# A change to a kernel

A Trainium2 kernel in Tile. Each change is traced through the code before it is run; then its result is given, and at the end why.

## The inputs

From the reference program:

~~~python
D_MODEL = 1024
BATCH = 1
SEQ = 256
DEPTH = 2
CHUNK = 64
N_MEM = 256
ROPE_THETA = 10000.0
LN_EPS = 1e-5
POOL_GROUPS = 4
POOL_GROUP_DIM = 128
POOL_WINDOWS = (2, 4, 8, 16)
POOL_WIDTH = POOL_GROUPS * POOL_GROUP_DIM
ATT_HEADS = 8
ATT_HEAD_DIM = 64
ATT_WIDTH = ATT_HEADS * ATT_HEAD_DIM
IDX_HEADS = 8
IDX_HEAD_DIM = 64
TOPK_MAX = 256
Q_BLOCK = 128
MEM_HEADS = 4
MEM_HEAD_DIM = 128
MEM_WIDTH = MEM_HEADS * MEM_HEAD_DIM
N_BRANCH = 3
BRANCH_WIDTH = 512
IN_WIDTHS = (POOL_WIDTH, ATT_WIDTH, ATT_WIDTH, ATT_WIDTH, IDX_HEADS * IDX_HEAD_DIM,
             IDX_HEAD_DIM, IDX_HEADS, MEM_WIDTH, N_BRANCH * D_MODEL)
D_IN = sum(IN_WIDTHS)
N_EXPERTS = 16
N_GROUPS = 4
EXPERTS_PER_GROUP = N_EXPERTS // N_GROUPS
TOP_K_EXPERTS = 2
GROUP_SCORE_TOPK = 2
D_EXPERT = 512
MOE_BLOCK = 128
DN_ALPHA = (2 * DEPTH) ** 0.25
DN_BETA = (8 * DEPTH) ** -0.25
kernel_name = 'hybrid_pool_dsa_mem_moe_deepnorm'
_drawn_inputs = setup_inputs
def setup_inputs(seed: int = 0) -> dict:
    key = jax.random.key(seed)
    ks = jax.random.split(key, 20)
    f32 = jnp.float32
    nrm = lambda k, shape, scale: jax.random.normal(k, shape, f32) * scale
    return {
        'x': nrm(ks[0], (BATCH, SEQ, D_MODEL), 1.0),
        'mem': nrm(ks[1], (BATCH, N_MEM, D_MODEL), 1.0),
        'positions': jnp.broadcast_to(jnp.arange(SEQ, dtype=jnp.int32)[None], (BATCH, SEQ)),
        'w_in': nrm(ks[2], (DEPTH, D_MODEL, D_IN), D_MODEL ** -0.5),
        'b_in': nrm(ks[3], (DEPTH, D_IN), 0.02),
        'pool_w': nrm(ks[4], (DEPTH, POOL_GROUPS, POOL_GROUP_DIM, POOL_GROUP_DIM), POOL_GROUP_DIM ** -0.5),
        'pool_scale': 1.0 + nrm(ks[5], (DEPTH, POOL_WIDTH), 0.02),
        'w_mem_kv': nrm(ks[6], (DEPTH, D_MODEL, 2 * MEM_WIDTH), D_MODEL ** -0.5),
        'w_br': nrm(ks[7], (DEPTH, N_BRANCH, BRANCH_WIDTH, D_MODEL), DN_BETA * BRANCH_WIDTH ** -0.5),
        'w_out': nrm(ks[8], (DEPTH, D_MODEL, D_MODEL), DN_BETA * D_MODEL ** -0.5),
        'ln1_g': 1.0 + nrm(ks[9], (DEPTH, D_MODEL), 0.02),
        'ln1_b': nrm(ks[10], (DEPTH, D_MODEL), 0.02),
        'w_router': nrm(ks[11], (D_MODEL, N_EXPERTS), D_MODEL ** -0.5),
        'router_bias': nrm(ks[12], (N_EXPERTS,), 0.01),
        'w1': nrm(ks[13], (DEPTH, N_EXPERTS, D_MODEL, D_EXPERT), D_MODEL ** -0.5),
        'w3': nrm(ks[14], (DEPTH, N_EXPERTS, D_MODEL, D_EXPERT), D_MODEL ** -0.5),
        'w2': nrm(ks[15], (DEPTH, N_EXPERTS, D_EXPERT, D_MODEL), DN_BETA * D_EXPERT ** -0.5),
        'ln2_g': 1.0 + nrm(ks[16], (DEPTH, D_MODEL), 0.02),
        'ln2_b': nrm(ks[17], (DEPTH, D_MODEL), 0.02),
    }
def setup_inputs(seed=0):
    import zlib
    import numpy as np
    out = dict(_drawn_inputs(seed))
    spreads = {}
    factors = {'b_in': 3.962, 'pool_scale': 6.046}
    for name, (base, spread) in spreads.items():
        noise = np.random.default_rng([zlib.crc32(name.encode()), seed]).standard_normal(out[name].shape)
        drawn = base * np.exp(spread * noise) if base else spread * noise
        out[name] = __import__('jax').numpy.asarray(drawn.astype(out[name].dtype))
    for name, factor in factors.items():
        out[name] = (out[name] * factor).astype(out[name].dtype)
    return out
~~~

## The kernel

This version passes the check below. Parts that the changes do not touch are left out, as marked.

~~~python
import math
from contextlib import ExitStack
import numpy as np
import concourse.bacc as _bacc
import concourse.bass as bass
import concourse.tile as tile
from concourse import mybir
from concourse.bass_utils import run_bass_kernel_spmd
F32 = mybir.dt.float32
F32R = mybir.dt.float32r
BF = mybir.dt.bfloat16
I32 = mybir.dt.int32
U32 = mybir.dt.uint32
AF = mybir.ActivationFunctionType
OP = mybir.AluOpType
AX = mybir.AxisListType
PSUM = bass.MemoryType.PSUM
D = 1024
T = 256
NL = 2
NE = 16
CAP = 64
ALPHA = float((2 * NL) ** 0.25)
# ... lines 24 to 36 left out
class Clock:
    WAIT = 0.15
    SAME = {"P": 0.0, "V": 0.12, "A": 0.12, "G": 0.12}
    def __init__(self):
        self.c = {e: 0.0 for e in "PVAG"}
        self.w, self.r, self.banks, self.psum = {}, {}, {}, set()
# ... lines 43 to 48 left out
    def _size(a):
        n = 1
        for _, c in a.ap[1:]:
# ... lines 52 to 58 left out
    def alloc(self, tag, bufs, t):
        b = self.banks.setdefault(tag, [None] * bufs)
# ... lines 61 to 66 left out
    def bank(self, tag, k):
        b = self.banks.get(tag)
        if b is None:
            return 0.0
        bufs = {"pj": 2, "at": 4, "tr": 2}[tag]
        return max(self.r.get(b[len(b) - bufs + i], 0.0) for i in range(k))
# ... lines 73 to 118 left out
def body(tc, out, xT, xtok, memT, pos, cst, par, lay, pw, vb, lnr, wi, wik, wm, wb, wo, w1, w3, w2):
# ... lines 120 to 122 left out
    V, S, G, PE = (Engine(e, k, clk) for e, k in ((nc.vector, "V"), (nc.scalar, "A"), (nc.gpsimd, "G"), (nc.tensor, "P")))
    ctx.enter_context(tc.manual_schedule())
    cp = ctx.enter_context(tc.tile_pool(name="cp", bufs=1))
    slots = ctx.enter_context(tc.tile_pool(name="slots", bufs=1))
    sm = ctx.enter_context(tc.tile_pool(name="sm", bufs=2))
    ps = ctx.enter_context(tc.tile_pool(name="ps", bufs=2, space=PSUM))
    def pj(name):
        return clk.alloc("pj", 2, ps.tile([128, 512], F32, name=name, tag="pj", bufs=2))
    def at(name):
# ... lines 132 to 138 stand in the diff
    live = {}
    nxt = [0]
    limit = [0]
    def take(name, shape, dt=F32):
        assert fl_, (name, sorted(held))
        h = fl_.pop(0)
        held[name] = h
        return slots.tile(shape, dt, name=name, tag=h)
    def again(slot, name, shape, dt=F32):
        return slots.tile(shape, dt, name=name, tag=held[slot])
    def pump():
        while nxt[0] < len(stream) and fl_ and len(live) < limit[0]:
            key, shape, src = stream[nxt[0]]
            t = take("ck_" + "_".join(map(str, key)), shape)
            if key == (NL - 1, "w2", NE // 2 - 1, 3):
# ... lines 154 to 159 left out
    def free(*names):
        for n in names:
            fl_.append(held.pop(n))
        pump()
    def ring(n):
        limit[0] = n
        pump()
    def get(*key):
        return live[key]
    def done(*key):
        live.pop(key)
        free("ck_" + "_".join(map(str, key)))
    def done_as(name, *key):
        live.pop(key)
        held[name] = held.pop("ck_" + "_".join(map(str, key)))
    def plan(l):
# ... lines 176 to 180 left out
        for nm in order:
# ... lines 182 to 198 left out
        for j in range(NE // 2):
            for nm, w, c in (("w1", w1, 512), ("w3", w3, 512), ("w2", w2, 1024 if j < NE // 2 - 1 else 256)):
                for q in range(4):
                    add((nm, j, q), w[l, j, :, 2048 * q:2048 * q + 2048], c)
    for l in range(NL):
# ... lines 204 to 210 stand in the diff
    half = cp.tile([128, 2], F32, name="half")
    gs8 = cp.tile([128, 2, 8], F32, name="gs8")
    Z = {}
    def bc1(a, n):
        return a.rearrange("p (o k) -> p o k", o=1).broadcast_to([128, n, a.shape[-1]])
    def bcl(a, n):
        return a.rearrange("p (k o) -> p k o", o=1).broadcast_to([128, a.shape[-1], n])
# ... lines 218 to 245 left out
    def rdy(*aps, bank=None, n=1, e="P"):
        return True, lambda: (all(clk.when(a, e) <= clk.now(e) + (e != "P") * TOL for a in aps)
                              and (bank is None or clk.bank(bank, n) + clk.WAIT <= clk.now(e)))
# ... lines 249 to 276 left out
    def split_x(raw, nm):
        hi = take(nm + "_h", [128, 8, 256], F32R)
        lo = take(nm + "_l", [128, 8, 256], F32R)
        for q in range(4):
            qs = slice(2 * q, 2 * q + 2)
# ... lines 282 to 286 left out
    def split(view, a, b):
        t = again(f"sp{nsplit[0] % 3}", "wsp", [128, 2, 1024], F32R)
# ... lines 289 to 292 left out
        fast = clk.c["G"] + 2.3 < clk.c["P"] + GLIM and clk.c["V"] > clk.c["P"] + VLIM
        (G if fast else V).tensor_tensor(lo, view, hi.bitcast(F32), op=OP.subtract)
        return hi, lo
    def mm3(p, ah, al, bh, bl, first, last):
        PE.matmul(p, ah, bh, start=first, stop=False)
        PE.matmul(p, ah, bl, start=False, stop=False)
        PE.matmul(p, al, bh, start=False, stop=last)
        nmm[0] += 1
        if not last and nmm[0] % POLL == 0:
            run_chains()
    def unit_cm(l, nm, i, c, x, evac, m=128, last=False):
        ck = get(l, nm, i)
        def fn(h, lo):
            p = pj(nm)[0:m, 0:256]
# ... lines 307 to 310 left out
        if last:
            done(l, nm, i)
    def units_cm4(l, nm, x, evac, which=(0, 1)):
        for i in which:
            for c in range(2):
# ... lines 316 to 319 left out
                unit_cm(l, nm, i, c, x, ev, last=c == 1)
    def units_tm(l, nm, x, evac):
        for hf in range(2):
            ck = get(l, nm, hf)
            box = []
# ... lines 325 to 331 stand in the diff
                            xs = slice(i * 128, (i + 1) * 128)
                            mm3(box[i][:, 0:256], x[0][:, k, xs], x[1][:, k, xs], h[:, kk], lo[:, kk], k == 0, k == 7)
                    if u == 1:
                        for i in range(2):
                            evac(i, hf, box[i][:, 0:256])
                        if hf == 1:
                            flags[nm] = 1
                unit(ck[:, 4 * u:4 * u + 4, :], 4, 256, fn)
            done(l, nm, hf)
# ... lines 341 to 347 left out
    def rotate(t, s, nb):
        G.tensor_tensor(s, s, bc1(Z["sin"], nb), op=OP.mult)
        V.tensor_tensor(t, t, bc1(Z["cos"], nb), op=OP.mult)
        yield rdy(s, e="V")
        V.tensor_tensor(t, t, s, op=OP.add)
    def rstd_of(mv, meanwhile=None):
# ... lines 354 to 357 left out
        G.tensor_tensor(y, ve, half[:, 0:2], op=OP.pow)
# ... lines 359 to 361 left out
        V.tensor_tensor(z, y, y, op=OP.mult)
        V.tensor_tensor(z, z, ve, op=OP.mult)
        V.scalar_tensor_tensor(y, z, 1.5, y, op0=OP.add, op1=OP.mult)
        return y
    def load_gb(l, w):
        gb = take("gb", [128, 2, D])
        o = (l * 4 + w) * D
        nc.gpsimd.dma_start(gb, bass.AP(tensor=lnr.tensor, offset=lnr.offset + o, ap=[[0, 128], [D, 2], [1, D]]))
        return gb
    def row_pairs(nm, lhs, rhs, i):
        K = 128 * (i + 1)
        done_ = {}
        def box(h):
            if h % 4 == 0:
                for d in range(2):
                    done_[h + d] = at(nm).rearrange("p (a k) -> p a k", k=256)
                for hh in range(h, h + 4):
                    r = slice((hh % 2) * 64, (hh % 2) * 64 + 64)
                    PE.matmul(done_[h + hh % 2][:, (hh - h) // 2, 0:K], lhs[r, hh // 2, i * 128:(i + 1) * 128], rhs(r, hh),
                              start=True, stop=True)
            return done_[h]
        return box
    def spread(l, w, hf, bank):
        p = bank("ln")
        for kk in range(4):
            PE.transpose(p[:, kk * 128:(kk + 1) * 128], ln_col(l, w, 4 * hf + kk).broadcast_to([128, 128]), ident)
        return p
    def warm(n):
        p = at("warm")
        for i in range(n):
            PE.matmul(p.rearrange("p (a b) -> p a b", b=128)[:, 0:2], ones, bc1(ones, 2), start=True, stop=True)
    def rope_tables(l):
        a2, a3 = Z["aux2"], Z["aux3"]
# ... lines 395 to 408 left out
        for _ in range(3):
# ... lines 410 to 432 left out
    def begin_layer(l):
        if l:
            for i in range(3):
                held[f"sp{i}"] = fl_.pop(0)
        return {"mkv": take("mkv", [128, 2, 4, 256])}
# ... lines 438 to 443 stand in the diff
    ck = take("ck_" + "_".join(map(str, key)), shape)
    for hf in range(2):
        ks = slice(4 * hf, 4 * hf + 4)
        nc.sync.dma_start(xraw[:, ks], xv[:, ks])
        nc.sync.dma_start(ck[:, ks], src[:, ks])
    live[key] = ck
    nxt[0] = 1
    nc.sync.dma_start(P, par)
    ring(2)
# ... lines 453 to 458 left out
    nc.sync.dma_start(Z["aux2"][:, 1536:1536 + L_N], lay)
    rc = cp.tile([128, 2], F32, name="rc")
    nc.sync.dma_start(rc, cst[:, C_SGN:C_SGN + 2])
    nc.sync.dma_start(C, cst)
    ring(3)
    memraw = take("memraw", [128, 8, 256])
    nc.sync.dma_start(memraw, memT.rearrange("p (k t) -> p k t", t=T))
    ring(8)
    G.memset(ones, 1.0)
    G.memset(half, -0.5)
    G.memset(gs8, -3.0e38)
    x0 = [take("x_" + a, [128, 8, 256], F32R) for a in "hl"]
    w0 = again("sp0", "wsp", [128, 2, 8, 128], F32R)
    nsplit[0] = 1
    for hf in range(2):
        for q in range(2 * hf, 2 * hf + 2):
            qs = slice(2 * q, 2 * q + 2)
            S.copy(x0[0][:, qs], xraw[:, qs])
            V.tensor_tensor(x0[1][:, qs], xraw[:, qs], x0[0][:, qs].bitcast(F32), op=OP.subtract)
        ks = slice(4 * hf, 4 * hf + 4)
# ... lines 479 to 481 left out
    free("xraw")
    first = [(w0[:, 0], w0[:, 1])]
    def load_layer(l, rope):
# ... lines 485 to 487 left out
        if l:
            yield flag("x")
            nc.gpsimd.dma_start(Z["aux2"][:, 1536:1536 + L_N], lay)
# ... lines 491 to 493 left out
        if l == 0:
            nc.gpsimd.dma_start(xt, xtok.rearrange("p (i d) -> p i d", d=D))
            V.tensor_copy(tri, Z["aux2"][:, 1536 + L_TRI:1536 + L_TRI + 128])
# ... lines 497 to 499 left out
    for l in range(NL):
        E = ahead
        def mem_units():
# ... lines 503 to 507 left out
            units_tm(l, "mv", mem, lambda i, hf, p: S.copy(mvv[:, i, hf * 256:(hf + 1) * 256], p))
# ... lines 509 to 516 left out
        ring(9 - l)
        aux, aux2, aux3 = Z["aux"], Z["aux2"], Z["aux3"]
        vbt = aux[:, 1024:1536]
        iqs = take("iqs", [128, 2, 4, 256])
        us = take("us", [128, 2, 4, 256])
        iq, u = iqs[:, 0], us[:, 0]
        ikw = aux3[0:72, 512:768]
        relb = [aux3[:, 768 + 512 * i:1280 + 512 * i] for i in range(2)] + [aux2[:, 512 * i:512 * i + 512] for i in range(3)]
# ... lines 525 to 527 left out
        def c_index():
# ... lines 529 to 537 left out
            yield rdy(ikw, bank="tr")
            p = tr("iwt")
            for i in range(2):
                PE.transpose(p[:, i * 8:(i + 1) * 8], ikw[64:72, i * 128:(i + 1) * 128], ident[64:72, 64:72])
# ... lines 542 to 547 left out
            for i in range(2):
                K = 128 * (i + 1)
                sc = bmask[i]
                box = row_pairs("idx", iq, lambda r, hh: ik[r, 0:K], i)
                for h in (0, 1, 4, 5):
                    if h % 4 == 0:
                        yield rdy(iq, ik, bank="at", n=2)
                    p = box(h)
# ... lines 556 to 577 left out
        def c_rot():
            yield flag("q")
            free("mem_h", "mem_l")
# ... lines 581 to 590 left out
        def c_att():
            yield flag("idx", "rot", "v")
            free("iqs")
            dsa, pp, pT = E["dsa"], E["pp"], E["pT"]
            for i in range(2):
                K = 128 * (i + 1)
                nk = i + 1
                mx = sm.tile([128, 8], F32, name="mx", tag="mx")
                nm = sm.tile([128, 8], F32, name="nm", tag="nm")
                su = sm.tile([128, 8], F32, name="su", tag="su")
                box = row_pairs("s", q, lambda r, hh: k_[r, hh // 2, 0:K], i)
                for h in (0, 1, 4, 5):
                    if h % 4 == 0:
                        yield rdy(q, k_, bank="at", n=2)
                    p = box(h)
# ... lines 606 to 626 left out
                for h in range(0, 8, nh_):
                    yield rdy(pp[:, h:h + nh_], bank="tr")
                    p = tr("ptr")
                    for a in range(nh_):
                        for b in range(nk):
                            o = (a * nk + b) * 128
                            PE.transpose(p[:, o:o + 128], pp[:, h + a, b * 128:(b + 1) * 128], ident)
                    yield rdy(p, e="A")
                    S.copy(pTv[:, h:h + nh_].rearrange("p h b t -> p (h b t)"), p)
                for hp in range(4):
                    yield rdy(pTv[:, 2 * hp:2 * hp + 2], bank="tr")
                    p = tr("av")
                    for b in range(nk):
                        for a in range(2):
                            h = 2 * hp + a
                            PE.matmul(p[a * 64:a * 64 + 64, 0:128], vv[:, b, h * 64:(h + 1) * 64], pTv[:, h, b],
                                      start=b == 0, stop=b == nk - 1)
                    ts_ = slice(i * 128, (i + 1) * 128)
# ... lines 645 to 648 left out
            free("qk", "pp", "pT")
            flags["att"] = 1
        def c_mem():
# ... lines 652 to 654 left out
            memo = take("memo", [128, 2, 4, 256], F32R)
            E["memo"] = memo
            mp = take("mp", [128, 2, 1024])
# ... lines 658 to 660 left out
            for i in range(2):
                ts_ = slice(i * 128, (i + 1) * 128)
# ... lines 663 to 665 left out
                for h2 in range(2):
                    yield rdy(mq, mk, bank="at")
                    p = at("ms").rearrange("p (a k) -> p a k", k=256)
                    for a in range(2):
                        h = 2 * h2 + a
                        PE.matmul(p[:, a], mq[:, h, ts_], mk[:, h], start=True, stop=True)
                    hs = slice(2 * h2, 2 * h2 + 2)
# ... lines 673 to 684 left out
                for h in range(0, 4, 2):
                    yield rdy(pp[:, h:h + 2], bank="tr")
                    p = tr("mtr")
                    for a in range(2):
                        for b in range(2):
                            o = (2 * a + b) * 128
                            PE.transpose(p[:, o:o + 128], pp[:, h + a, b * 128:(b + 1) * 128], ident)
                    yield rdy(p, e="A")
                    S.copy(pTv[:, h:h + 2].rearrange("p h b t -> p (h b t)"), p)
                for h in range(4):
                    yield rdy(pTv[:, h], bank="tr")
# ... lines 696 to 740 left out
        def c_router():
            o = P_LN + l * 32
            yield flag("q", "tri")
            t = aux2[:, 1536 + L_TRI:1536 + L_TRI + 128].rearrange("p (k e) -> p k e", e=16)
            ws = aux2[:, 1984:2016]
            G.tensor_tensor(t, wrg, bcl(P[:, o + 8:o + 16], 16), op=OP.mult)
            G.tensor_tensor(wrg, wrg, bcl(P[:, o:o + 8], 16), op=OP.mult)
# ... lines 748 to 750 left out
            yield rdy(ws, bank="tr")
            p = tr("wc")
            PE.matmul(p[:, 0:32], aux2[:, 1536 + L_ONE:1536 + L_ONE + 128], ws, start=True, stop=True)
# ... lines 754 to 763 left out
        unit_cm(l, "ikw", 0, 0, x, ev, m=72, last=True)
        if l == 0:
            E["mem"] = split_x(memraw, "mem")
            free("memraw")
            mem_units()
        qk = take("qk", [128, 2, 4, 256])
        vm = take("vm", [128, 2, 4, 256])
# ... lines 771 to 773 left out
        ring(3)
        units_cm4(l, "k", x, ev_bias(k_, B_K))
        units_tm(l, "v", x, lambda i, hf, p: V.tensor_tensor(
            vv[:, i, hf * 256:(hf + 1) * 256], p, vbt[:, hf * 256:(hf + 1) * 256], op=OP.add))
        E["dsa"] = take("dsa", [128, 2, 4, 256], F32R)
        E["pp"] = take("pp", [128, 8, 256])
        E["pT"] = take("pT", [128, 2048])
# ... lines 781 to 787 left out
        def c_sig():
# ... lines 789 to 800 left out
            ring(10)
        chain(c_sig())
        for cp_ in range(4):
            for n in range(3):
                for c in range(2):
                    b = 3 * (2 * cp_ + c) + n
                    if b // 8 not in gt:
                        gt[b // 8] = take(f"g{b // 8}", [128, 8, 256])
# ... lines 809 to 813 left out
                    unit_cm(l, "g", 4 * n + cp_, c, x, ev, last=c == 1)
        settle()
        mg = []
        def begin_wb():
            free("x_h", "x_l", "aux", "aux3")
            mg.append(take("mg_0", [128, 2, 4, 256], F32R))
            ring(13)
        brs = (E["pl"], E["dsa"], E["memo"])
        for c in range(8):
            ck = get(l, "wb", c)
            box = {}
            def wb_mm(h, lo, n, k0):
                p = (pj("wb") if n < 2 else tr("wb"))[:, 0:256]
# ... lines 827 to 829 left out
            def fa(h, lo, c=c, box=box):
                if c == 0:
                    begin_wb()
                if c == 4:
                    mg.append(take("mg_1", [128, 2, 4, 256], F32R))
                    ring(13)
                m, m2, m3 = (aux2[:, 768 * (c % 2) + 256 * a:768 * (c % 2) + 256 * a + 256] for a in range(3))
                box["m3"] = m3
                box["m"], box["m2"] = m, m2
# ... lines 839 to 842 left out
                (V if c == 7 else G).tensor_tensor(m, m, m2, op=OP.add)
            def fb(h, lo, c=c, box=box):
                m = box["m"]
                m3 = box["m3"]
                p = wb_mm(h, lo, 2, 0)
                V.tensor_tensor(m3, p, gate(2, c), op=OP.mult)
                if c in (2, 5):
                    if c == 5:
                        ring(14)
                    free(f"g{c // 3}")
# ... lines 853 to 864 left out
        def router(g):
            def go():
                nT = aux2[:, 512 * (g % 3):512 * (g % 3) + 512].rearrange("p (k t) -> p k t", t=256)
                if g < 3:
                    yield rdy(xt[:, :, g * 256:(g + 1) * 256], bank="tr")
                p = tr("xtr")
                for i in range(2):
                    for kk in range(2):
                        k = 2 * g + kk
                        PE.transpose(p[:, kk * 256 + i * 128:kk * 256 + (i + 1) * 128],
                                     xt[:, i, k * 128:(k + 1) * 128], ident)
# ... lines 876 to 880 left out
                if not lg:
                    lg.extend(pj("rt")[:, 0:16] for _ in range(2))
                for k in (2 * g, 2 * g + 1):
                    for i in range(2):
                        PE.matmul(lg[i], nT[:, k - 2 * g, i * 128:(i + 1) * 128], wrg[:, k], start=k == 0, stop=k == 7)
            return go()
        for g, kq in ((0, 0), (1, 0), (0, 1), (1, 1), (2, 0), (2, 1), (3, 0), (3, 1)):
            ck = get(l, "wo", g)
            def fo(h, lo, g=g, kq=kq):
                if (g, kq) == (0, 0):
                    run_deferred()
                    free("g2", "dsa", "memo", "pl")
                    ring(18)
                if kq == 0:
                    po[g] = [at("wo") for _ in range(2)]
                for i in range(2):
                    p = po[g][i][:, 0:256]
                    for kk in range(4):
                        k = 4 * kq + kk
                        ts_ = slice(i * 128, (i + 1) * 128)
                        mm3(p, mg[kq][:, 0, kk, ts_], mg[kq][:, 1, kk, ts_], h[:, kk], lo[:, kk], k == 0, k == 7)
                    if kq == 1:
                        xs = xt[:, i, g * 256:(g + 1) * 256]
                        V.scalar_tensor_tensor(xs, xs, ALPHA, p, op0=OP.mult, op1=OP.add)
                        V.bn_stats(st[:, i, g], xs)
# ... lines 906 to 912 left out
        free("sp0", "sp1", "sp2", "mg_0", "mg_1")
        ring(20)
# ... lines 915 to 918 left out
        nm = sm.tile([128, 2], F32, name="nmean", tag="mnm")
# ... lines 920 to 926 left out
        nh = [take("nh_h", [128, 2, D], F32R), take("nh_l", [128, 2, D], F32R)]
# ... lines 928 to 933 left out
        V.tensor_tensor(nb, nm, y, op=OP.mult)
        S.activation(sco, lt, AF.Sigmoid)
        for i, h in ((0, 0), (1, 0), (0, 1), (1, 1)):
            cs = slice(h * 512, (h + 1) * 512)
            for dst in (nh[0], xt) if h == 0 else (nh[0],):
                S.activation(dst[:, i, cs], xt[:, i, cs], AF.Identity, bias=nb[:, i:i + 1], scale=y[:, i:i + 1])
            if h == 0:
                G.tensor_tensor(nh[1][:, i, cs], xt[:, i, cs], nh[0][:, i, cs].bitcast(F32), op=OP.subtract)
# ... lines 942 to 962 left out
        V.tensor_tensor(ne, bc1(C[:, C_I4:C_I4 + 4], 2), ix[:, :, 0:1].broadcast_to([128, 2, 4]), op=OP.not_equal)
# ... lines 964 to 973 left out
        V.tensor_scalar(mb, val, float(np.float32(2.0e38)), None, op0=OP.is_equal)
        rk = tr("rk")
        PE.matmul(rk[:, 0:16], tri, mb[:, 0], start=True, stop=True)
        PE.matmul(rk[:, 16:32], ones, mb[:, 0], start=True, stop=False)
        PE.matmul(rk[:, 16:32], tri, mb[:, 1], start=False, stop=True)
        PE.matmul(rk[:, 32:48], ones, mb[:, 0], start=True, stop=False)
        PE.matmul(rk[:, 32:48], ones, mb[:, 1], start=False, stop=True)
# ... lines 981 to 983 left out
        XG = [take("xg", [128, 8, 256])]
        gsl = rt([128, 8], "gsl")
        Gt = rt([128, 2, 16], "Gt")
        Go = rt([128, 2, 16], "Go")
        fl = rt([1, 1], "fl", I32)
        PT, PQ = {}, {}
        ppt = [sm.tile([128, 2, 256], F32R, name="Pq", tag="pq", bufs=1)]
        def slot():
            ppt.append(ppt.pop(0))
            return ppt[-1]
        def onehot(qd):
            Pq = PQ[qd] = slot()
# ... lines 996 to 1008 stand in the diff
                                  start=i == 0 and hl == 0, stop=i == 1 and hl == 1)
                if (c < 4 if qd == 0 else c % 2 == 0):
                    S.activation(xg[:, c], o, AF.Identity, bias=ln_col(l, 1, c), scale=ln_col(l, 0, c))
                else:
                    V.tensor_scalar(xg[:, c], o, ln_col(l, 0, c), ln_col(l, 1, c), op0=OP.mult, op1=OP.add)
        def gates_moe():
# ... lines 1015 to 1019 left out
            V.tensor_tensor(Gt, tmp, bcl(ws, 16), op=OP.mult)
            V.scalar_tensor_tensor(Go, rkv[:, 0:2], float(CAP), Gt, op0=OP.is_ge, op1=OP.mult)
            cm = rt([128, 1], "cm")
            V.tensor_reduce(cm, rkv[:, 2], axis=AX.X, op=OP.max)
# ... lines 1024 to 1030 stand in the diff
                              start=i == 0, stop=i == 1)
            for jj in range(2):
                j = 2 * qd + jj
                V.tensor_copy(gsl[0:64, j:j + 1], p[0:64, jj * 16 + 2 * j:jj * 16 + 2 * j + 1])
# ... lines 1035 to 1041 stand in the diff
                                 Pq[:, i, jj * 128:(jj + 1) * 128].bitcast(F32), ident)
# ... lines 1043 to 1049 stand in the diff
                for k in range(8):
                    p = tr("oxt")
                    for i in range(2):
                        PE.matmul(p[:, i * 128:(i + 1) * 128], nh[0][:, i, k * 128:(k + 1) * 128].bitcast(F32),
                                  ident, start=True, stop=False)
                        PE.matmul(p[:, i * 128:(i + 1) * 128], nh[1][:, i, k * 128:(k + 1) * 128].bitcast(F32),
# ... lines 1056 to 1062 stand in the diff
                        j, a = e // 2, e % 2
                        for i, w in enumerate((w1, w3)):
                            nc.gpsimd.dma_start(wt[:, i].rearrange("p (q k) c -> p q k c", k=2),
                                              w[l, j].rearrange("p (q e k c) -> p q e k c", q=4, e=2, k=2)[:, :, a, :, fs])
                        ph = [tr("oh1"), tr("oh3")]
                        for w in range(2):
                            for k in range(8):
                                PE.matmul(ph[w][:, 0:256], wt[:, w, k], xo[:, k], start=k == 0, stop=k == 7)
                        w2t = again("hs", "w2t", [128, 1280])
# ... lines 1072 to 1077 stand in the diff
                            parts = [(0, 2048 * (f // 2) + 1024 * a + 512 * (f % 2), 512)]
                            if l + 1 < NL:
                                parts += [(256 * q, 2048 * q + 1024 * a + 256 * f, 256) for q in (2, 3)]
                            else:
                                parts += [(512, 4096 + 1024 * a + 256 * f, 256)]
                                parts += [(768 + 128 * n, 6144 + 1024 * n + 512 * a + 128 * f, 128) for n in range(2)]
                        for d, o, n in parts:
# ... lines 1085 to 1112 stand in the diff
                V.scalar_tensor_tensor(yt[:, 1, a:b], p, gsl[:, j:j + 1], yt[:, 0, a:b].bitcast(F32),
                                       op0=OP.mult, op1=OP.subtract)
        def stats(a, b):
            for q in range(a // 256, b // 256):
                for i in range(2):
                    V.bn_stats(st2[:, i, q], xt[:, i, q * 256:q * 256 + 256])
        def early_mem(j):
            return j == NE // 2 - 1 and l + 1 < NL
        onehot(0)
# ... lines 1122 to 1129 stand in the diff
            qd, jj = j // 2, j % 2
            if early_mem(j):
                ring(8)
# ... lines 1133 to 1148 stand in the diff
                    mk_units(l + 1, mem_hl, ahead["mkv"], (0,))
                for q in range(4):
                    for kk in range(2):
                        k = 2 * q + kk
                        for a in range(2):
                            o = jj * 128 + a * 64
                            PE.matmul(p[a * 64:(a + 1) * 64], XG[0][:, k, o:o + 64], get(l, nm, j, q)[:, 2 * a + kk],
                                      start=k == 0, stop=k == 7)
                    if j == 0 and nm == "w1" and q == 3:
                        done_as("hs", l, nm, j, q)
                    else:
                        done(l, nm, j, q)
# ... lines 1161 to 1167 stand in the diff
                if nm == "w1":
                    hs = again("hs", "hs", [128, 2, 512])
# ... lines 1170 to 1197 stand in the diff
                free("xg")
                if early:
                    begin_aux()
                    rope = rope_tables(l + 1)
# ... lines 1202 to 1210 stand in the diff
            if not early:
                rest()
            hT = hid.rearrange("p (f s) -> p f s", s=128)
            if j == NE // 2 - 1:
                y7 = take("yt7", [128, 2, D], F32 if tail else F32R)
            if j == 0:
                ring(NH if l + 1 == NL else NH - 5)
            if j < NE // 2 - 1:
                yp = [pj("y"), pj("y")]
                for f in range(4):
                    for hf in range(2):
                        for a in range(2):
                            PE.matmul(yp[hf][a * 64:(a + 1) * 64], hT[:, f, a * 64:(a + 1) * 64],
                                      get(l, "w2", j, f)[:, a, hf * 512:(hf + 1) * 512], start=f == 0, stop=f == 3)
                    if j == 0 and f == 3:
                        done_as("yt", l, "w2", j, f)
# ... lines 1227 to 1232 stand in the diff
                if j == 0:
# ... lines 1234 to 1241 stand in the diff
                    for w in range(2):
                        for hf in range(2):
                            S.copy(gb[:, w, hf * 512:hf * 512 + 512], spread(l, 2 + w, hf, tr))
# ... lines 1245 to 1251 stand in the diff
                        w = get(l, "w2", j, q)
                        if n == 0:
                            w = w[:, 4 * a + 2 * (f % 2):4 * a + 2 * (f % 2) + 2].rearrange("p k c -> p (k c)")
                        elif hi_ - lo_ == 128:
                            w = w[:, 4 * (n - 2) + 2 * a + f // 2, 128 * (f % 2):128 * (f % 2) + 128]
                        else:
                            w = w[:, 4 * a + f]
                        PE.matmul(p[a * 64:(a + 1) * 64], hT[:, f, a * 64:(a + 1) * 64], w, start=f == 0, stop=f == 3)
                    if f % 2 == 1 and n == 0 or f == 3 and n and hi_ % 256 == 0:
# ... lines 1261 to 1277 stand in the diff
            y2 = rstd_of(mv2)
            V.scalar_tensor_tensor(nb2, mv2[:, :, 0], -1.0, y2, op0=OP.mult, op1=OP.mult)
            return y2
# ... lines 1281 to 1288 stand in the diff
                y2 = finish_stats()
                yield rdy(y2)
                V.tensor_scalar(xt[:, 0], xt[:, 0], mv2[:, 0, 0:1], y2[:, 0:1], op0=OP.subtract, op1=OP.mult)
                S.activation(xt[:, 1], xt[:, 1], AF.Identity, bias=nb2[:, 1:2], scale=y2[:, 1:2])
                xr = take("xraw", [128, 8, 256])
                hi = take("x_h", [128, 8, 256], F32R)
                lo = take("x_l", [128, 8, 256], F32R)
                def parts(k):
                    qs = slice(k - 1, k + 1)
                    S.copy(hi[:, qs], xr[:, qs])
                    V.tensor_tensor(lo[:, qs], xr[:, qs], hi[:, qs].bitcast(F32), op=OP.subtract)
                for k2 in range(4):
                    yield rdy(xt, bank="at")
                    p = at("xtr").rearrange("p (k t) -> p k t", t=256)
                    for kk in range(2):
                        for i in range(2):
                            k = 2 * k2 + kk
                            PE.transpose(p[:, kk, i * 128:(i + 1) * 128], xt[:, i, k * 128:(k + 1) * 128], ident)
# ... lines 1307 to 1313 left out
                free("xraw")
                flags["x"] = 1
                for i in range(2):
                    for o, op in ((0, OP.mult), (1, OP.add)):
                        yield True, lambda t=clk.c["P"] + 9.0: clk.c["P"] >= t
                        G.tensor_tensor(xt[:, i], xt[:, i], gb[:, o], op=op)
# ... lines 1320 to 1327 stand in the diff
                return xt[:, i, hf * 512:hf * 512 + 512], gb[:, 0, hf * 512:hf * 512 + 512], gb[:, 1, hf * 512:hf * 512 + 512]
            def store(i, hf):
                nc.sync.dma_start(out[0, i * 128:(i + 1) * 128, hf * 512:(hf + 1) * 512], block(i, hf)[0])
            for i, hf in ((1, 0), (0, 1), (1, 1)):
                xs = block(i, hf)[0]
                S.activation(xs, xs, AF.Identity, bias=nb2[:, i:i + 1], scale=y2[:, i:i + 1])
            for i, hf, e in ((0, 0, None), (1, 0, G), (0, 1, V), (1, 1, V)):
                xs, g_, b_ = block(i, hf)
                if e is None:
                    V.scalar_tensor_tensor(xs, xs, mv2[:, i, 0:1], g_, op0=OP.subtract, op1=OP.mult)
                    V.scalar_tensor_tensor(xs, xs, y2[:, i:i + 1], b_, op0=OP.mult, op1=OP.add)
                else:
                    e.tensor_tensor(xs, xs, g_, op=OP.mult)
                    e.tensor_tensor(xs, xs, b_, op=OP.add)
            for i, hf in ((0, 0), (0, 1), (1, 0), (1, 1)):
                store(i, hf)
# ... lines 1344 to 1366 left out
def kernel(x, mem, positions, w_in, b_in, pool_w, pool_scale, w_mem_kv, w_br, w_out, ln1_g, ln1_b,
           w_router, router_bias, w1, w3, w2, ln2_g, ln2_b):
    A = lambda a: np.asarray(a)
    x, mem, w_in, b_in = A(x), A(mem), A(w_in), A(b_in)
    w_mem_kv, w_br, w_out, w1, w3, w2 = A(w_mem_kv), A(w_br), A(w_out), A(w1), A(w3), A(w2)
# ... lines 1372 to 1381 left out
    for l in range(NL):
# ... lines 1383 to 1393 left out
    arr["pw"] = np.ascontiguousarray(A(pool_w).transpose(0, 2, 1, 3)).reshape(NL, 128, 512)
    arr["vb"] = np.ascontiguousarray(b_in[:, 1536:2048])
    arr["lnr"] = np.stack([A(ln1_g), A(ln1_b), A(ln2_g), A(ln2_b)], axis=1).copy()
    arr["wi"] = np.stack([np.stack([kmajor(w_in[l][:, s:s + 256]) for s in starts]) for l in range(NL)])
    arr["wik"] = np.stack([kmajor(w_in[l][:, 2560:2632]) for l in range(NL)])
    arr["wm"] = np.stack([np.stack([kmajor(w_mem_kv[l][:, s:s + 256]) for s in range(0, D, 256)]) for l in range(NL)])
    arr["wb"] = np.stack([np.stack([kmajor(w_br[l].reshape(1536, D)[:, s:s + 128]) for s in range(0, D, 128)])
                          for l in range(NL)])
    arr["wo"] = np.stack([np.stack([kmajor(w_out[l][:, s:s + 256]) for s in range(0, D, 256)]) for l in range(NL)])
    for n, w in (("w1", w1), ("w3", w3)):
        w = w.reshape(NL, NE // 2, 2, 4, 2, 128, 512).transpose(0, 1, 5, 3, 2, 4, 6)
        arr[n] = np.ascontiguousarray(w).reshape(NL, NE // 2, 128, 8192)
    w = w2.reshape(NL, NE // 2, 2, 4, 128, 1024)
    arr["w2"] = np.ascontiguousarray(w.transpose(0, 1, 4, 3, 2, 5)).reshape(NL, NE // 2, 128, 8192)
    w = w[:, -1].transpose(0, 3, 2, 1, 4)
    last = arr["w2"][:, -1]
    last[:, :, 0:4096] = w[..., 0:512].reshape(NL, 128, 2, 2, 2, 512).transpose(0, 1, 2, 4, 3, 5).reshape(NL, 128, 4096)
    last[:, :, 4096:] = w[..., 512:].reshape(NL, 128, 4, 2, 2, 256).transpose(0, 1, 4, 3, 2, 5).reshape(NL, 128, 4096)
    last[-1, :, 6144:] = w[-1, ..., 768:].reshape(128, 4, 2, 2, 128).transpose(0, 3, 2, 1, 4).reshape(128, 2048)
    nc = _bacc.Bacc("TRN2", target_bir_lowering=False, num_devices=1)
    aps = {n: nc.dram_tensor(n, a.shape, mybir.dt.from_np(a.dtype), kind="ExternalInput").ap() for n, a in arr.items()}
    o = nc.dram_tensor("out_0_dram", (1, T, D), F32, kind="ExternalOutput").ap()
# ... lines 1416 to 1419 left out
~~~

## The check

Each version is built for the chip and then run in the instruction-level simulator with its race detector on. The run must end, and the outputs must be finite and agree with the reference within bounds. A version can fail by a data race, a semaphore race, a deadlock, NaN or inf, wrong values, a read of memory that it has not written, or a refusal by the build. The simulator fills memory that was never written with NaN and refuses most reads of bytes that still belong to an earlier tile. Tile gives a tile its slot at its first write; tiles of one tag take their slots in the order in which the code first writes them, while other ready work may be reordered; a deadlock over slots is found when the kernel is built. The race detector takes semaphore waits and drains, with what follows from them, as order. Queue order serves between TensorE's matmuls and transposes, except in the row-tile case below; on another engine it does not order a compute instruction's write after an earlier compute instruction's read, whatever the distance. It also counts as data races, when nothing orders them, two engines on one PSUM bank and 32-partition quadrant, reads included; two matmuls from different row tiles of one tiling mode into one bank and quadrant; and two Pool instructions in which different Q7 cores both read or both write the same 16 partitions, the cores being counted from each operand's start partition. A wait on an engine's compute instruction covers its earlier compute instructions. Most reads of SBUF or PSUM bytes last written under another tensor's name are refused, padding included.

## Change 1, to the kernel above

~~~diff
--- before.py
+++ after.py
@@ -132,7 +132,7 @@
         return clk.alloc("at", 4, ps.tile([128, 512], F32, name=name, tag="at", bufs=4))
     def tr(name):
         return clk.alloc("tr", 2, ps.tile([128, 512], F32, name=name, tag="tr", bufs=2))
-    NH = 24
+    NH = 25
     fl_ = [f"H{i}" for i in range(NH)]
     held = {}
     stream = []
@@ -204,7 +204,6 @@
         plan(l)
     C = cp.tile([128, C_N], F32, name="C")
     P = cp.tile([128, P_N], F32, name="P")
-    xt = cp.tile([128, 2, D], F32, name="xt")
     ident = C[:, C_ID:C_ID + 128]
     tri = cp.tile([128, 128], BF, name="tri")
     ones = cp.tile([128, 128], BF, name="ones")
@@ -325,7 +324,7 @@
             for u in range(2):
                 def fn(h, lo, u=u, hf=hf, box=box):
                     if u == 0:
-                        box.extend((at if hf else pj)(nm) for _ in range(2))
+                        box.extend((at if hf and l == 0 else pj)(nm) for _ in range(2))
                     for i in range(2):
                         for kk in range(4):
                             k = 4 * u + kk
@@ -438,6 +437,7 @@
     def begin_aux():
         for a in ("aux", "aux2", "aux3"):
             Z[a] = take(a, [128, 2048])
+    xt = take("xt", [128, 2, D])
     xraw = take("xraw", [128, 8, 256])
     xv = xT.rearrange("p (k t) -> p k t", t=T)
     key, shape, src = stream[0]
@@ -996,13 +996,13 @@
             for i in range(2):
                 V.tensor_tensor(Pq[:, i].rearrange("p (e r) -> p e r", r=64), bc1(C[:, C_RK:C_RK + 64], 4),
                                 bcl(rkm[:, i, 4 * qd:4 * qd + 4], 64), op=OP.is_equal)
-        def gather(qd, c0=0, c1=8):
+        def gather(qd, banks, c0=0, c1=8):
             Pq = PQ[qd]
             if qd == 1:
                 XG[0] = again("xg", "xg", [128, 8, 256])
             xg = XG[0]
             for c in range(c0, c1):
-                o = (tr if c % 2 == 0 else at)("gx")[:, 0:256]
+                o = banks[c % 2]("gx")[:, 0:256]
                 for i in range(2):
                     for hl in range(2):
                         PE.matmul(o, nh[hl][:, i, c * 128:(c + 1) * 128], Pq[:, i],
@@ -1024,7 +1024,7 @@
             V.tensor_scalar(fl, cm[0:1], float(CAP), None, op0=OP.is_gt)
         def slot_gates(qd):
             Pq = PQ[qd]
-            p = at("gs")
+            p = pj("gs")
             for jj in range(2):
                 for i in range(2):
                     PE.matmul(p[:, jj * 16:(jj + 1) * 16], Pq[:, i, jj * 128:(jj + 1) * 128].bitcast(F32), Gt[:, i],
@@ -1035,7 +1035,7 @@
                 V.tensor_copy(gsl[64:128, j:j + 1], p[64:128, jj * 16 + 2 * j + 1:jj * 16 + 2 * j + 2])
         def placement(qd):
             Pq = PQ.pop(qd)
-            p = tr("pt")
+            p = pj("pt")
             for jj in range(2):
                 for i in range(2):
                     PE.transpose(p[:, jj * 256 + i * 128:jj * 256 + (i + 1) * 128],
@@ -1043,7 +1043,7 @@
             t = slot()
             V.tensor_copy(t, p.rearrange("p (j t) -> p j t", t=256))
             PT[qd] = t
-        def overflow():
+        def overflow(acc):
             v_ = nc.values_load(fl[0:1, 0:1], min_val=0, max_val=1)
             with tc.If(v_ > 0):
                 xo = again("xg", "xo", [128, 8, 256])
@@ -1056,7 +1056,6 @@
                                   ident, start=False, stop=True)
                     V.tensor_scalar(xo[:, k], p[:, 0:256], ln_col(l, 0, k), ln_col(l, 1, k), op0=OP.mult, op1=OP.add)
                 for e in range(NE):
-                    yo = [at("yo") for _ in range(4)]
                     for f in range(4):
                         wt = again("hs", "wt", [128, 2, 8, 128])
                         fs = slice(f * 128, (f + 1) * 128)
@@ -1072,6 +1071,9 @@
                         ht = w2t[:, 1024:1280]
                         S.activation(ht, ph[0][:, 0:256], AF.Silu)
                         V.tensor_tensor(ht, ht, ph[1][:, 0:256], op=OP.mult)
+                        for i in range(2):
+                            PE.transpose(ph[0][:, 256 + i * 128:384 + i * 128], Go[:, i, e:e + 1].broadcast_to([128, 128]), ident)
+                        V.tensor_tensor(ht, ht, ph[0][:, 256:512], op=OP.mult)
                         o = 2048 * f + 1024 * a
                         parts = [(0, o, 1024)]
                         if j == NE // 2 - 1:
@@ -1085,28 +1087,30 @@
                             nc.gpsimd.dma_start(w2t[:, d:d + n], w2[l, j, :, o:o + n])
                         for i in range(2):
                             for hf in range(2):
-                                PE.matmul(yo[2 * i + hf], ht[:, i * 128:(i + 1) * 128], w2t[:, hf * 512:(hf + 1) * 512],
-                                          start=f == 0, stop=f == 3)
-                    for i in range(2):
-                        for hf in range(2):
-                            xs = xt[:, i, hf * 512:(hf + 1) * 512]
-                            V.scalar_tensor_tensor(xs, yo[2 * i + hf], Go[:, i, e:e + 1], xs, op0=OP.mult, op1=OP.add)
+                                PE.matmul(acc[i][hf], ht[:, i * 128:(i + 1) * 128], w2t[:, hf * 512:(hf + 1) * 512],
+                                          start=False, stop=False)
         st2 = sm.tile([128, 2, 4, 6], F32, name="st2", tag="st")
-        def combine_part(j, yt, a, b, bank=tr):
-            o = a if j == NE // 2 - 1 else 0
+        acc = []
+        def combine(j, yt, hf):
+            if not acc:
+                acc.extend([at("acc"), at("acc")] for _ in range(2))
             for i in range(2):
-                p = bank("cb")[:, 0:b - a]
-                sel = PT[j // 2][:, j % 2, i * 128:(i + 1) * 128]
+                for hl in range(2):
+                    PE.matmul(acc[i][hf], PT[j // 2][:, j % 2, i * 128:(i + 1) * 128], yt[:, hl],
+                              start=j == 0 and hl == 0, stop=j == NE // 2 - 2 and hl == 1)
+                if j == NE // 2 - 2:
+                    xs = xt[:, i, hf * 512:hf * 512 + 512]
+                    V.scalar_tensor_tensor(xs, xs, ALPHA, acc[i][hf], op0=OP.mult, op1=OP.add)
+        def combine_last(yt, a, b):
+            for i in range(2):
+                p = at("cb")[:, 0:b - a]
+                sel = PT[3][:, 1, i * 128:(i + 1) * 128]
                 if yt.dtype == F32:
                     PE.matmul(p, sel.bitcast(F32), yt[:, 0, a:b], start=True, stop=True)
                 else:
                     for hl in range(2):
-                        PE.matmul(p, sel, yt[:, hl, o:o + b - a], start=hl == 0, stop=hl == 1)
-                xs = xt[:, i, a:b]
-                if j == 0:
-                    V.scalar_tensor_tensor(xs, xs, ALPHA, p, op0=OP.mult, op1=OP.add)
-                else:
-                    V.tensor_tensor(xs, xs, p, op=OP.add)
+                        PE.matmul(p, sel, yt[:, hl, a:b], start=hl == 0, stop=hl == 1)
+                V.tensor_tensor(xt[:, i, a:b], xt[:, i, a:b], p, op=OP.add)
         def scaled(j, yt, p, a, b):
             S.activation(yt[:, 0, a:b], p, AF.Copy, scale=gsl[:, j:j + 1])
             if yt.dtype == F32R:
@@ -1122,8 +1126,8 @@
         for i in range(2):
             V.tensor_scalar(xt[:, i, 512:], xt[:, i, 512:], mv[:, i, 0:1], y[:, i:i + 1], op0=OP.subtract, op1=OP.mult)
             V.tensor_tensor(nh[1][:, i, 512:], xt[:, i, 512:], nh[0][:, i, 512:].bitcast(F32), op=OP.subtract)
-        gather(0, 0, 3)
-        free("aux2")
+        gather(0, (at, at), 0, 3)
+        free("aux2", "xt")
         ring(NH if l + 1 == NL else NH - 3)
         prev = None
         for j in range(NE // 2):
@@ -1133,16 +1137,28 @@
                 mem_hl = split_x(get(l + 1, "memraw", 0), "mem")
                 done(l + 1, "memraw", 0)
             if j == NE // 2 - 2:
+                xt = again("xt", "xt", [128, 2, D])
+                for hf in range(2):
+                    for i in range(2):
+                        hs_ = slice(hf * 512, hf * 512 + 512)
+                        G.tensor_tensor(xt[:, i, hs_], nh[0][:, i, hs_].bitcast(F32), nh[1][:, i, hs_].bitcast(F32), op=OP.add)
+                ring(NH if l + 1 == NL else NH - 6)
                 if l + 1 == NL:
                     held["gb"] = held.pop("nh_h")
                 else:
                     free("nh_h")
                 free("nh_l")
+            def affine(hf):
+                g_, b_ = spread(l, 0, hf, pj), spread(l, 1, hf, pj)
+                for i in range(2):
+                    xs = xt[:, i, hf * 512:hf * 512 + 512]
+                    V.tensor_tensor(xs, xs, g_, op=OP.mult)
+                    V.tensor_tensor(xs, xs, b_, op=OP.add)
             tail = l + 1 == NL and j == NE // 2 - 1
             hp = {}
             early = early_mem(j)
             for nm in ("w1", "w3"):
-                p = at("h" + nm)
+                p = tr("h" + nm)
                 if early and nm == "w3":
                     ahead = begin_layer(l + 1)
                     ahead["mem"] = mem_hl
@@ -1161,7 +1177,7 @@
                     if early and nm == "w3" and q % 2:
                         step()
                     if j == 0 and nm == "w1" and q < 2:
-                        gather(0, 3 * q + 3, min(3 * q + 6, 8))
+                        gather(0, (at, at), 3 * q + 3, min(3 * q + 6, 8))
                         if q:
                             gates_moe()
                 hp[nm] = p
@@ -1170,28 +1186,22 @@
                     sil, hid = hs[:, 0], hs[:, 1]
                     S.activation(sil, p, AF.Silu)
                     if prev is not None:
-                        combine_part(prev[0], yt, 0, 512)
+                        combine(prev[0], yt, 0)
                         scaled(prev[0], yt, prev[1], 0, 512)
+                    if j == NE // 2 - 2:
+                        affine(0)
             V.tensor_tensor(sil, sil, hp["w3"], op=OP.mult)
             if prev is not None:
-                combine_part(prev[0], yt, 512, 1024, at)
-            def affine(hf, bank=tr):
-                g_, b_ = spread(l, 0, hf, bank), spread(l, 1, hf, bank)
-                for i in range(2):
-                    xs = xt[:, i, hf * 512:hf * 512 + 512]
-                    V.tensor_tensor(xs, xs, g_, op=OP.mult)
-                    V.tensor_tensor(xs, xs, b_, op=OP.add)
+                combine(prev[0], yt, 1)
             def rest():
                 if jj == 0:
                     slot_gates(qd)
                     if j:
                         placement(qd)
-                if j == 0:
-                    affine(1, at)
-                elif jj == 0 and qd < 3:
+                if 0 < j and jj == 0 and qd < 3:
                     onehot(qd + 1)
                 if jj == 1 and 0 < qd < 3:
-                    gather(qd + 1)
+                    gather(qd + 1, (tr, pj))
             if early:
                 rest()
             if j == NE // 2 - 1:
@@ -1202,9 +1212,9 @@
                     next(rope)
                     chain(load_layer(l + 1, rope))
                     mk_units(l + 1, mem_hl, ahead["mkv"], (1,))
-            if j == 0:
-                affine(0)
-            p = at("ht")
+            if j == NE // 2 - 2:
+                affine(1)
+            p = tr("ht")
             for f in range(4):
                 PE.transpose(p[:, f * 128:(f + 1) * 128], sil[:, f * 128:(f + 1) * 128], ident)
             S.copy(hid, p)
@@ -1227,6 +1237,8 @@
                         yt = again("yt", "yt", [128, 4, 512], F32R)
                         ppt.extend(yt[:, i].rearrange("p (i t) -> p i t", t=256) for i in (2, 3))
                         ppt.append(ppt.pop(0))
+                    elif j == NE // 2 - 3 and f == 3:
+                        done_as("xt", l, "w2", j, f)
                     else:
                         done(l, "w2", j, f)
                 scaled(j, yt, yp[0], 0, 512)
@@ -1234,8 +1246,8 @@
                     placement(0)
                     onehot(1)
                 if j == 1:
-                    overflow()
-                    gather(1)
+                    overflow(acc)
+                    gather(1, (tr, tr))
                 prev = (j, yp[1])
                 if "gb" in held:
                     gb = again("gb", "gb", [128, 2, D])
@@ -1245,7 +1257,7 @@
                 continue
             pieces = [(0, 512), (512, 768)] + ([(768, 896), (896, 1024)] if tail else [(768, 1024)])
             for n, (lo_, hi_) in enumerate(pieces):
-                p = (at if n >= 2 else pj)("y")[:, 0:hi_ - lo_]
+                p = (tr if n >= 2 else pj)("y")[:, 0:hi_ - lo_]
                 for f in range(4):
                     q = f // 2 if n == 0 else min(n, 2) + 1
                     for a in range(2):
@@ -1261,17 +1273,16 @@
                         done(l, "w2", j, q)
                 scaled(j, y7, p, lo_, hi_)
                 if n == 1:
-                    combine_part(j, y7, 0, 512)
+                    combine_last(y7, 0, 512)
                     stats(0, 512)
                 if n == 2 and tail:
-                    combine_part(j, y7, 512, 768)
+                    combine_last(y7, 512, 768)
                     stats(512, 768)
         free("hs")
         if l + 1 == NL:
             free("yt")
         mv2 = sm.tile([128, 2, 2], F32, name="mvar2", tag="mvar")
         nb2 = sm.tile([128, 2], F32, name="nb2", tag="msu")
-        last = NE // 2 - 1
         def finish_stats():
             for i in range(2):
                 V.bn_aggr(mv2[:, i], st2[:, i])
@@ -1281,8 +1292,8 @@
         if l + 1 < NL:
             def next_x(l=l, y7=y7):
                 for q in (2, 3):
-                    yield rdy(y7[:, 1, q * 256:q * 256 + 256], bank="tr", n=2)
-                    combine_part(last, y7, q * 256, q * 256 + 256)
+                    yield rdy(y7[:, 1, q * 256:q * 256 + 256], bank="at", n=2)
+                    combine_last(y7, q * 256, q * 256 + 256)
                     stats(q * 256, q * 256 + 256)
                 free("yt7", "yt")
                 gb = load_gb(l, 2)
@@ -1320,8 +1331,8 @@
                 free("gb")
             chain(next_x())
         else:
-            combine_part(last, y7, 768, 896)
-            combine_part(last, y7, 896, 1024, at)
+            for a in (768, 896):
+                combine_last(y7, a, a + 128)
             stats(768, 1024)
             y2 = finish_stats()
             def block(i, hf):
~~~

### Trace

1. The hunks, in order.
- `NH` goes from 24 to 25. The `cp` tile `xt` is removed and becomes `take("xt")`, held in an H slot.
- `units_tm` takes its second-half boxes from `pj` when l is 1.
- `gather` gets a bank pair. `slot_gates` and `placement` move to `pj`.
- `overflow` adds into `acc` and scales `ht` by a transposed `Go`.
- `combine` keeps four `at` banks open. `combine_last` handles pair 7.
- `xt` is freed before the expert loop, regained by `done_as("xt", ...)` at j=5, and rebuilt from `nh` at j=6.
- `affine` moves from j=0 to j=6. `hw1`, `hw3`, `ht` and the late y pieces move to `tr`.
- `next_x` and the tail call `combine_last`.

2. SBUF space. One slot holds 2048 F32, 8 KiB per partition. `xt` in `cp` was [128, 2, 1024] F32, also 8 KiB. The total is unchanged.

3. Can `take` meet an empty `fl_`? Before the expert loop `xt` holds one of 25 slots, leaving the former 24.
- After `free("aux2", "xt")` at l=0, the named holders are `nh_h`, `nh_l` and `xg`; `ring(22)` fills 25.
- After `hs` and `yt` are converted at j=0, five are named and `ring(NH - 5)` gives 20, again 25.
- At j=5, f=3, `done_as` turns one live chunk into `xt`: 6 named, at most 19 live. It does not pump, and `ring(NH - 6)`=19 comes before the next free.
- At j=7, named are `xt`, `xg`, `hs` and `yt`, with at most 19 live. Two slots are left for `mem_h` and `mem_l`, as many as with 24 slots and no held `xt`.

The count closes. In the last layer the stream runs out, so dones leave room for `yt7`.

4. Who writes `xt` under its current name? At l=0 the gpsimd DMA in `load_layer` fills it. The reads that build `nh` precede the free. Does anything read it between the free and j=6? The old j=0 `affine`, the per-pair updates and the overflow update are all gone. At j=6 `again("xt", ...)` makes a new tile in the slot of w2 (5, 3), and four Pool adds write both token rows and both halves. Each reads `nh[0]` and `nh[1]`, SBUF operands starting at partition 0, legal for Pool. Only then is `nh_h` renamed `gb` or freed and `nh_l` freed. The last gather (quarter 3) runs in `rest()` at j=5. At l=1 `held["xt"]` is still present from layer 0, so its free succeeds. The closures read the body variable, hence the newest tile.

5. Values of the rebuilt row. `nh[1]` is the normalized row minus `nh[0]`, so the sum restores it up to rounding of the low part. `affine(0)` runs after w1 at j=6 and `affine(1)` later at j=6. At j=7 `combine(6, yt, 0)` and `combine(6, yt, 1)` compute ALPHA*xs + acc. Both halves have gain and bias by then. Pair 7 is added afterwards, and the stats follow each added range.

6. Accumulation flags. At j=1 `acc` takes four `at` tiles. For pair 0, hl 0 has start=True, hl 1 False. Pairs 1 to 6 use False, and pair 6, hl 1 stops. Each (i, hf) has its own bank, so no other start clears its bits; the Trainium skill (PSUM page) makes first_mm clear a whole bank per quadrant, so separate banks matter here. Is any `at` bank requested during j=1..7 before the final reads? `hw1`, `hw3`, `ht` use `tr`; gathers use (tr, tr) and (tr, pj); gates and placement use `pj`; overflow uses `tr`; the `gb` spread uses `tr`. The first `at` request after that in the printed code is `combine_last`, after both halves of pair 6 are read. In early w3, `mk_units` stands between those halves; its body is not shown, but the printed `unit_cm` uses `pj`.

7. Does `pj` overrun the pending `yp[1]`? At j=0 `yp` takes both banks. `scaled` reads `yp[0]`, then `placement(0)` takes that bank; no second `pj` request occurs until `scaled(prev...)` after w1 of j=1. `gather(1)` uses (tr, tr), avoiding it. At j=3 and 5 the `pj` gather is in `rest()`, after that read. At j=6 `affine(0)` stands after `scaled`. At j=7 `mk_units` starts in w3, also after it.

8. Does `tr` overrun `hw1`? During the j=0 w1 loop the gathers use (at, at), before `acc` exists. `gates_moe` has hidden lines; its printed inputs are `rkv` and small tiles. `hw3` is read before `rest()`, so `gather(2, (tr, pj))` meets a readable bank. The piece banks at j=7 are consumed by `scaled` one at a time.

9. One-hot slots. After j=0 the order is Y2, Y3, A. PT0=Y2, PQ1=Y3. At j=2: PT1=A, PQ2=Y2; PT0's last use, `combine(1)`, precedes `rest()`. At j=4: PT2=Y3, PQ3=A, after `combine(3)`. At j=6: PT3=Y2. No live selector is overwritten. `combine_last` reads `PT[3][:, 1]`, pair 7's half.

10. Overflow. `overflow(acc)` runs at j=1 after `combine(0)` in both halves, so all four banks are started. The transpose of `Go[:, i, e:e + 1]` broadcast to [128, 128] gives token t's gate in column t of every row, matching `ht` [feature, token]. It lands in columns 256:512 of `ph[0]`, whose columns 0:256 were already read by Silu. Its start clears bits, not data. The multiply has one PSUM input, legal on VectorE. ALPHA multiplies only xs, so the gated sum has the right weight.

11. `units_tm` at l=1. With `at`, boxes held across u=0 and u=1 could compete with `next_x`, which now requests two `at` banks per quarter. With `pj`, hf=1 repeats the hf=0 pattern: both old boxes are evacuated in `fn` at u=1 before the new pair is written. `next_x` in its printed lines asks for no `pj`, and each `cb` bank is read immediately. In that generator `free("yt7", "yt")` follows both remaining quarters.

12. Names. `last` is removed and every printed use is replaced. `hs_` does not shadow `hs`. Bank total stays 2+4+2=8.

13. Forecast: the riskiest new access is the long-open `acc` in all four `at` banks. It is closed by moving every printed intermediate user to `tr` or `pj` and by the last read in `combine(6, yt, 1)` preceding `combine_last`. The regained `xt` slot is closed by `done_as("xt", ...)` and the four Pool writes. No fault remains in the printed lines; the residue is hidden bank users inside early layer-1 work. A pass is expected.

Verdict before the run: it passes the check (chance of passing: 85 in 100).

### Result

The version passed the check.

## Why change 1 passed

A near version deadlocked:

~~~text
DeadlockException: Deadlock detected!
Tile gx_3235 (needed by I-3236, InstMatmult from kernel.py::114) is waiting for a slot of tag 'tr' of pool 'ps' (bufs=2); all of that tag's slots are held by hw1_3222, rk_3179.
Tile ck_0_w2_1_3_3251 (needed by I-3252, InstDMACopy from kernel.py::157) is waiting for a slot of tag 'H10' of pool 'slots' (bufs=1); all of that tag's slots are held by ck_0_w1_0_1_2360.
If the tiles on a line above must be live at the same time, raise bufs= for their tag or give some of them another tag.
  line 1428, in kernel: with tile.TileContext(nc) as tc:
~~~

From that version to this one (the hunks that bear on the fault; 8 others are left out):

~~~diff
--- before.py
+++ after.py
@@ -1174,5 +1178,5 @@
                         step()
                     if j == 0 and nm == "w1" and q < 2:
-                        gather(0, (tr, at), 3 * q + 3, min(3 * q + 6, 8))
+                        gather(0, (at, at), 3 * q + 3, min(3 * q + 6, 8))
                         if q:
                             gates_moe()
~~~

The tightest place is the w1 loop at j = 0. `tr` has two banks. `rk = tr("rk")` holds one, likely until `gates_moe()` reads `rkv` (the line making that view is left out). `p = tr("h" + nm)` holds the other until the Silu after q = 3. The gathers at q = 0 and q = 1 are issued between those points, and `gates_moe()` comes only after the second. `gather(0, (at, at), 3 * q + 3, min(3 * q + 6, 8))` keeps them off `tr`, and the four `at` banks are free there because `acc` is first taken at j = 1.

The near version had `(tr, at)` on that line. At q = 0 it covers c = 3, 4, 5, so c = 4 asks for `tr`. The message shows `gx_3235` waiting with `hw1_3222` and `rk_3179` holding both slots. Each release stands later in the code. The second line, `ck_0_w2_1_3` waiting on `ck_0_w1_0_1`, is likely a consequence: that chunk's q = 1 matmuls stand behind the blocked one. In the kernel before the change, `hw1` was an `at` tile, so `tr` had a bank to spare. The slot rule comes from the message and the code: a bank is reusable only after its tile's last use.

On a chip. No chip run of this version is shown, and a pass in the simulator leaves that open.

The trace in hindsight. The forecast was right. Step 8 decided it: it names `(at, at)` and places those gathers before `acc` exists. It did not count `rk`, the other `tr` holder through both gathers, so it closed the risk only in part, and step 13 ranked the open `acc` banks first instead. Recounted: 22 + 3, 20 + 5 and 19 + 6 are each 25 slots; PSUM is 2 + 4 + 2 = 8 banks; the one-hot order of step 9 holds. Steps 6, 8 and 13 rested partly on left-out lines (`mk_units`, `gates_moe`, early layer-1 work). The result settles those bank doubts for the check. Whether the overflow branch of step 10 was taken is not shown.

To carry over. When a change moves a long-lived accumulator into a two-bank PSUM tag, list every tile of that tag still unread across the accumulator's loop, including ones allocated well before it, and check that nothing issued inside the loop asks for a third bank.
